# A change to a kernel

A Trainium2 kernel in raw Bass. Each change is traced through the code before it is run; then its result is given, and at the end why.

## The inputs

From the reference program:

~~~python
D_MODEL = 1024
BATCH = 1
SEQ = 1024
DEPTH = 1
DEC_BATCH = 8
DEC_SEQ = 4
PAST_LEN = 1024
PAGE_SIZE = 128
HEAD_DIM = 64
A_HEADS = 8
A_KV_HEADS = 2
A_GROUP = A_HEADS // A_KV_HEADS
IDX_HEADS = 8
IDX_DIM = 64
TOPK_MAX = 256
B_HEADS = 4
N_GROUPS = 3
DILATED_GROUPS = ((128, 1), (512, 4), (2048, 16))
MEM_TOKENS = 256
MEM_HEADS = 4
D_FF = ((8 * D_MODEL // 3 + 255) // 256) * 256
ROPE_THETA = 10000.0
RMS_EPS = 1e-6
BLOCK_Q = 128
A_Q = A_HEADS * HEAD_DIM
A_KV = A_KV_HEADS * HEAD_DIM
IDX_Q = IDX_HEADS * IDX_DIM
B_W = B_HEADS * HEAD_DIM
MEM_W = MEM_HEADS * HEAD_DIM
IN_SPLITS = (A_Q, A_KV, A_KV, IDX_Q, IDX_DIM, IDX_HEADS) + (B_W,) * (3 * N_GROUPS) + (D_MODEL, D_MODEL)
D_IN = sum(IN_SPLITS)
SPLIT_OFFSETS = tuple(int(c) for c in np.cumsum(IN_SPLITS)[:-1])
ATTN_SCALE = HEAD_DIM ** -0.5
IDX_SCALE = (IDX_HEADS * IDX_DIM) ** -0.5
kernel_name = "hybrid_dsa_dilated_gated_decoder_step"
~~~

The reference program's inputs, by name, type and shape:

~~~text
x_prompt: float32 [1, 1024, 1024]
x_sample: float32 [8, 4, 1024]
mem_prompt: float32 [1, 256, 1024]
cache_attn_kv: float32 [1, 80, 128, 2, 2, 64]
cache_idx_k: float32 [1, 80, 128, 64]
cache_win1_kv: float32 [1, 8, 128, 2, 4, 64]
cache_win2_kv: float32 [1, 8, 512, 2, 4, 64]
cache_win3_kv: float32 [1, 8, 1024, 2, 4, 64]
cache_mem_kv: float32 [1, 8, 256, 2, 4, 64]
page_table: int32 [8, 8]
g_mix: float32 [1, 1024]
w_in: float32 [1, 1024, 5704]
w_br_a: float32 [1, 512, 1024]
w_br_b: float32 [1, 256, 1024]
w_out: float32 [1, 1024, 1024]
g_mem: float32 [1, 1024]
w_mem_q: float32 [1, 1024, 256]
w_mem_kv: float32 [1, 1024, 512]
w_mem_o: float32 [1, 256, 1024]
g_ffn: float32 [1, 1024]
w_ffn_in: float32 [1, 1024, 5632]
w_ffn_out: float32 [1, 2816, 1024]
g_final: float32 [1024]
~~~

## The kernel

This version passes the check below. Parts that the changes do not touch are left out, as marked.

~~~python
import numpy as np
import concourse.bass as bass
from concourse import mybir
from contextlib import ExitStack
F32 = mybir.dt.float32
F32R = mybir.dt.float32r
I32 = mybir.dt.int32
ALU = mybir.AluOpType
ACT = mybir.ActivationFunctionType
AX = mybir.AxisListType.X
P = 128
D = 1024
KC = D // P
SEQ = 1024
NT = SEQ // P
DB, DS = 8, 4
NS = DB * DS
T = SEQ + NS
TILES = NT + 1
TP = TILES * P
THIRD = T // 3
PAST, PAGE = 1024, 128
NPG = PAST // PAGE
HD = 64
AH, AKV = 8, 2
IH = 8
BH = 4
GROUPS = ((128, 1), (512, 4), (2048, 16))
MEMT = 256
# ... lines 30 to 36 stand in the diff
C_QA, C_KA, C_VA, C_QI, C_KI, C_WI = 0, 512, 640, 768, 1280, 1344
C_B = 1352
C_GATE = 3656
# ... lines 40 to 47 stand in the diff
    PROJ += [(f"b{_g}0", C_B + ZB * _g, 384, 6), (f"b{_g}1", C_B + ZB * _g + 384, 384, 2)]
GATES = [("gate", C_GATE + 384 * m, min(384, D_IN - C_GATE - 384 * m), 0) for m in range(6)]
COLS = PROJ + GATES
RAW = 2
NIDX = 2
STEPS = [(n, i, None) for n in range(len(PROJ)) for i in range(TILES)]
for _n in range(len(PROJ), len(COLS)):
    STEPS += [(_n, m, third) for m in range(COLS[_n][2] // P) for third in range(3)]
FIRST_STEP = [min(s for s, st in enumerate(STEPS) if st[0] == n) for n in range(len(COLS))] + [len(STEPS)]
SEL_TILES = list(range(TOPK // P, NT))
PAIRS = [(i, hp) for i in reversed(SEL_TILES) for hp in range(IH // 2)]
PAIR_AT = {FIRST_STEP[NIDX] + 1 + p: p for p in range(len(PAIRS))}
SAMPLE_FROM = FIRST_STEP[NIDX] + 2 + len(PAIRS)
PAGES_AT = {SAMPLE_FROM + 2 * b: b for b in range(DB + 1)}
SUM_AT = SAMPLE_FROM + 2 * DB + 2
EARLY = 8
GATE_FROM = FIRST_STEP[len(PROJ)]
WIN_UNITS = [(g, b) for g in range(3) for b in (0, 2, 4, 6, 1, 3, 5, 7)]
# ... lines 66 to 68 left out
for _u in range(len(WIN_UNITS)):
    LOADS_AT.setdefault(GATE_FROM + 3 * _u // 2 - 4, []).append(_u)
NEW_AT, LOGITS_AT, PROBS_AT = GATE_FROM + 24, GATE_FROM + 37, GATE_FROM + 40
READ_AT = {}
for _u in range(len(WIN_UNITS)):
    READ_AT.setdefault(GATE_FROM + 41 + 6 * _u // len(WIN_UNITS), []).append(_u)
TURNS = [s for s in range(FIRST_STEP[NIDX]) if STEPS[s][0] or STEPS[s][1] in SEL_TILES]
SEL_OFF = {}
_o = 0
for _i in SEL_TILES:
    SEL_OFF[_i] = _o
    _o += (_i + 1) * P
SEL_OFF["s"] = _o
NKS = PAST + NS
SEL_COLS = _o + NKS
def constants():
# ... lines 85 to 90 left out
    cos, sin = np.cos(ang).astype(np.float32), np.sin(ang).astype(np.float32)
    rope = np.zeros((TP, 2 * HD), np.float32)
# ... lines 93 to 110 left out
    win[:, 0:P] = np.where(np.arange(P)[None] >= qt[:, None], 0.0, NEG)
    same = qb[:, None] == b[None]
    win[:, 384:416] = np.where(same & (t[None] <= qt[:, None]), 0.0, NEG)
    win[:, 416:448] = win[:, 448:480] = np.where(same & (t[None] == qt[:, None]), 0.0, NEG)
# ... lines 115 to 117 left out
def alloc(nc, ctx):
    def sb(name, shape, dt=F32):
        return ctx.enter_context(nc.sbuf_tensor(name, shape, dt))
# ... lines 121 to 123 left out
    def sem(name):
        handles.append(nc.alloc_semaphore(name))
        return handles[-1]
# ... lines 127 to 130 left out
    ctx.callback(retire)
    return sb, ps, sem
def project_and_select(nc, d, sel, spare):
# ... lines 134 to 141 stand in the diff
        x_in = sb("x_in", [P, 2, D])
        gain = sb("gain", [P, D])
        stat = sb("stat", [P, TILES, 3])
# ... lines 145 to 158 stand in the diff
        w_rows = sb("w_rows", [P, 2])
        qis_row = sb("qis_row", [P, 2, HD])
# ... lines 161 to 167 stand in the diff
        v_new = relu[0:3 * NS, 3, 768:1024]
        q_exp = gain[:, 0:768].rearrange("p (g h e) -> p g h e", g=3, h=BH)
        q_near_t = ki_t[:, 0:768].rearrange("p (g c r) -> p g c r", g=3, c=2)
        k_new_t = ki_t[:, 768:960].rearrange("p (g c r) -> p g c r", g=3, c=2)
        q_near_row = ki_t[:, 960:1152].rearrange("p (g e) -> p g e", g=3)
        win = flat_rope[:, 0:512]
# ... lines 174 to 182 stand in the diff
        pz = ps("pz", [P, 2, 512])
        pt = ps("pt", [P, 2, 512])
        big = ps("big", [P, 2, 1024])
# ... lines 186 to 200 left out
        s_pad = sem("s_pad")
        s_z = sem("s_z")
        s_zev = sem("s_zev")
        s_pool = sem("s_pool")
        s_rot = sem("s_rot")
        s_store = [sem(f"s_store{u}") for u in range(3)]
# ... lines 207 to 213 stand in the diff
        s_pages = sem("s_pages")
        s_row = sem("s_row")
        s_kpage = [sem(f"s_kpage{u}") for u in range(2)]
# ... lines 217 to 220 left out
        s_qst = sem("s_qst")
        s_qstev = sem("s_qstev")
        s_wsel = sem("s_wsel")
# ... lines 224 to 230 stand in the diff
        s_new = sem("s_new")
        s_mul = sem("s_mul")
        s_half = sem("s_half")
# ... lines 234 to 246 left out
        s_ptev = sem("s_ptev")
        s_clear = sem("s_clear")
        s_read = sem("s_read")
# ... lines 250 to 256 stand in the diff
            else:
                sp.wait_ge(s_kpt, b - 1)
            for j in range(NPG):
                pg = sp.value_load(pages[0:1, b * NPG + j:b * NPG + j + 1], min_val=0, max_val=d["n_phys"] - 1)
                sp.dma_start(ki_page[:, b % 2, j, :], d["cache_idx_k"][bass.ds(pg, 1), :, :].rearrange("a p e -> (a p) e")).then_inc(s_kpage[b % 2], 16)
        def unit_rows(g, b):
            c = d["cache_win"][g][b]
            if g == 0:
                return c[0:P, :].unsqueeze(1)
# ... lines 266 to 272 stand in the diff
        def rows(i):
            return (i * P, NS if i == NT else P)
        def stores(s):
# ... lines 276 to 284 left out
            def add(dst, a, b):
                out.append((dst, z[0:r, u, a:b]))
            if kind == "qi" and samp:
                add(d["z_qi"][:, 0:256], 0, 256)
            if kind == "qki":
                add(d["new_idx_k_sample"] if samp else d["new_idx_k_prompt"][r0:r0 + r, :], 256, 320)
                if samp:
                    add(d["z_qi"][:, 256:512], 0, 256)
                    out.append((d["z_wi"], wi[0:NS, NT, :]))
# ... lines 294 to 316 left out
        stored, count = [], [0, 0, 0]
        for s in range(len(STEPS)):
            count[s % 3] += 16 * len(stores(s))
            stored.append(count[s % 3])
        stored_all = list(count)
        dots = [(i, 2 * hp + e) for i, hp in PAIRS for e in range(2)]
        with nc.Block() as block:
            @block.sync
            def _(sp):
# ... lines 326 to 338 left out
                def load_near(u):
                    g, b = WIN_UNITS[u]
                    if u == 0:
                        sp.wait_ge(s_ssum, 3)
                        sp.wait_ge(s_sdot, DB)
                    if b == 0:
                        e = FIRST_STEP[4 + 2 * g] + NT
                        sp.wait_ge(s_store[e % 3], stored[e])
                    if u >= 3:
                        sp.wait_ge(s_logit, u - 2)
                    sp.dma_start(q_near[:, u % 3, :], d["z_qb"][g][b * DS:(b + 1) * DS, :].rearrange("t c -> (t c)").partition_broadcast(P)).then_inc(s_near[u % 3], 16)
                    if u >= 2:
                        sp.wait_ge(s_mul, u - 1)
                    src = unit_rows(g, b)
                    sp.dma_start(k_near[0:WIN_KEYS[g], u % 2, 0:WIN_RES[g] * 256].rearrange("p (r c) -> p r c", c=256),
                                 src[:, :, 0:256]).then_inc(s_knear[u % 2], 16)
                def load_new():
# ... lines 356 to 362 left out
                    for g in range(3):
                        new = d["z_b"][g][SEQ:T, :]
# ... lines 365 to 367 left out
                def load_values(u):
                    g, b = WIN_UNITS[u]
                    if u == 2:
                        sp.wait_ge(s_mul, len(WIN_UNITS))
# ... lines 372 to 382 left out
                sp.dma_start(rope[:, :, :], d["rope"].rearrange("(i p) c -> p i c", p=P)).then_inc(s_const, 16)
                sp.dma_start(tri[:, :], d["tri_idx"]).then_inc(s_const, 16)
                sp.dma_start(new_idx[:, :], d["new_idx"]).then_inc(s_const, 16)
                sp.dma_start(row_sel[:, :, :], d["row_sel"].rearrange("p (a c) -> p a c", a=2)).then_inc(s_const, 16)
# ... lines 387 to 396 left out
                last = FIRST_STEP[NIDX] - 1
# ... lines 398 to 400 left out
                for u in range(2):
                    sp.dma_start(w_rows[:, u:u + 1], zw[u].unsqueeze(1)).then_inc(s_row, 16)
# ... lines 403 to 424 left out
            def _(act):
# ... lines 426 to 432 left out
                def norm_stat(i):
                    r0, r = rows(i)
                    act.wait_ge(s_x[i % 2], 16 * (i // 2 + 1))
                    act.activation(relu[0:r, i % 2, :], x_in[0:r, i % 2, :], ACT.Square, accum_out=stat[0:r, i, 0:1]).then_inc(s_ssq, 1)
# ... lines 437 to 440 left out
                def hi_norm(i):
                    r0, r = rows(i)
                    act.wait_ge(s_xt, i + 1)
                    for u in range(2):
                        a = act.activation(n_hi[:, 4 * u:4 * u + 4, r0:r0 + r], big[:, i % 2, 512 * u:512 * u + 512].rearrange("p (k c) -> p k c", c=P)[:, :, 0:r], ACT.Copy)
                    a.then_inc(s_nhi, 1)
                def evac(s):
# ... lines 448 to 451 left out
                        act.wait_ge(s_store[u], stored[s - 3])
                    if third is not None:
                        act.activation(z[:, u, 0:THIRD], pz[:, s % 2, 0:THIRD], ACT.Sigmoid).then_inc(s_zev, 1)
# ... lines 455 to 461 stand in the diff
                    if s not in TURNS:
                        return
# ... lines 464 to 467 left out
                    if n == 0:
                        q0 = c0 - 2 * P
                        act.activation(qi_t[:, 0:2, q0:q0 + P], pt[:, q % 2, 0:256].rearrange("p (a c) -> p a c", a=2), ACT.Copy).then_inc(s_ztev, 1)
                    else:
                        if i in SEL_TILES:
                            q0 = c0 - 2 * P
                            act.activation(qi_t[:, 2:4, q0:q0 + P], pt[:, q % 2, 0:256].rearrange("p (a c) -> p a c", a=2), ACT.Copy)
                        act.activation(ki_t[:, c0:c0 + P], pt[:, q % 2, 256:384], ACT.Copy).then_inc(s_ztev, 1)
                def store(s):
# ... lines 477 to 481 left out
                    if COLS[n][0] == "qki":
                        act.wait_ge(s_wi, i + 1)
                    for dst, src in stores(s):
                        act.dma_start(dst, src).then_inc(s_store[s % 3], 16)
                def step(s):
                    n, i, _ = STEPS[s]
                    k = s - FIRST_STEP[n]
                    last = FIRST_STEP[n + 1] - FIRST_STEP[n] - 1
# ... lines 490 to 517 left out
                def relu_pair(p):
                    i, hp = PAIRS[p]
                    n = (i + 1) * P
                    for e in range(2):
                        j = 2 * p + e
                        act.wait_ge(s_dot, p + 1)
                        if j >= 4:
                            act.wait_ge(s_acc, j - 3)
                        act.activation(relu[:, j % 4, 0:n], big[:, e, 0:n], ACT.Relu).then_inc(s_relu, 1)
# ... lines 527 to 558 left out
                def relu_past(u):
                    act.wait_ge(s_sdot, 4 * u + 4)
                    act.wait_ge(s_acc, len(dots))
                    act.activation(srelu[:, u, 0:PAST], big[:, u, :], ACT.Relu).then_inc(s_srelu, 1)
                for s in range(FIRST_STEP[NIDX], len(STEPS)):
                    n, i, third = STEPS[s]
                    k = s - FIRST_STEP[n]
                    last = FIRST_STEP[n + 1] - FIRST_STEP[n] - 1
# ... lines 567 to 592 left out
                    if SUM_AT <= s < SUM_AT + 3:
# ... lines 594 to 596 left out
                        act.activation(sel[0:NS, o:o + THIRD], pt[0:NS, 1, 0:THIRD], ACT.Copy).then_inc(s_scs, 1)
# ... lines 598 to 604 left out
                act.wait_ge(s_read, len(WIN_UNITS))
# ... lines 606 to 614 left out
            def _(pool):
# ... lines 616 to 621 left out
                done = [0]
                def rotate(s):
                    n, i, _ = STEPS[s]
                    nh = COLS[n][3]
                    u = s % 3
# ... lines 627 to 649 stand in the diff
                for s in range(FIRST_STEP[len(PROJ)]):
                    n, i, _ = STEPS[s]
                    if i == 3:
# ... lines 653 to 656 left out
                def products(u):
                    g, b = WIN_UNITS[u]
# ... lines 659 to 674 left out
                for n in range(len(PROJ) + 1, len(COLS) + 1):
                    for j in range(2):
# ... lines 677 to 680 left out
                        if n == len(COLS) - 1 and j == 0:
                            pool.wait_ge(s_logit, len(WIN_UNITS))
                            pool.memset(flat_relu[:, 0:2368], 0.0).then_inc(s_clear, 1)
# ... lines 684 to 690 left out
            def _(dve):
                own = [0]
                def chain(ins):
                    own[0] += 1
                    ins.then_inc(s_dve, 1)
                    dve.wait_ge(s_dve, own[0])
# ... lines 697 to 700 left out
                def normed(i):
                    r0, r = rows(i)
                    dve.wait_ge(s_sqrt, i + 1)
                    chain(dve.reciprocal(stat[0:r, i, 0:1], stat[0:r, i, 1:2]))
                    dve.scalar_tensor_tensor(out=x_in[0:r, i % 2, :], in0=x_in[0:r, i % 2, :], scalar=stat[0:r, i, 0:1],
                                             in1=gain[0:r, :], op0=ALU.mult, op1=ALU.mult).then_inc(s_xn, 1)
                def lo_norm(i):
                    r0, r = rows(i)
                    dve.wait_ge(s_nhi, i + 1)
                    for u in range(2):
                        a = dve.tensor_tensor(n_lo[:, 4 * u:4 * u + 4, r0:r0 + r],
                                              big[:, i % 2, 512 * u:512 * u + 512].rearrange("p (k c) -> p k c", c=P)[:, :, 0:r],
                                              n_hi[:, 4 * u:4 * u + 4, r0:r0 + r].bitcast(F32), ALU.subtract)
# ... lines 714 to 719 left out
                for i in range(TILES):
                    lo_norm(i)
                    if i + 2 < TILES:
# ... lines 723 to 730 stand in the diff
                    acc = sel[:, SEL_OFF[i]:SEL_OFF[i] + n]
                    for e in range(2):
# ... lines 733 to 784 stand in the diff
                                      AX, ALU.add).then_inc(s_logit, 1)
                    if u == 6:
                        dve.wait_ge(s_new, 16 * 11)
# ... lines 788 to 791 left out
                for g in range(3):
                    c, w = P * g, WIN_KEYS[g]
                    dve.tensor_tensor_reduce(out=probs[:, c:c + w], in0=pt[:, 0, c:c + w], in1=win[:, c:c + w], scale=-ATT_SCALE, scalar=3.0e38,
                                             op0=ALU.add, op1=ALU.min, accum_out=st[:, 0, g:g + 1])
                    c = 384 + NS * g
                    t = dve.tensor_tensor_reduce(out=probs[:, c:c + NS], in0=pt[:, 0, c:c + NS], in1=win[:, c:c + NS], scale=-ATT_SCALE,
                                                 scalar=3.0e38, op0=ALU.add, op1=ALU.min, accum_out=st[:, 1, g:g + 1])
                chain(t)
                dve.tensor_tensor(st[:, 2, :], st[:, 0, :], st[:, 1, :], ALU.min).then_inc(s_soft, 1)
                dve.wait_ge(s_soft, 1)
                chain(dve.tensor_reduce(st[:, 7, 0:1], st[:, 2, :], AX, ALU.min))
                dve.tensor_tensor(st[:, 5, :], st[:, 7, 0:1].broadcast_to([P, 3]), st[:, 2, :], ALU.subtract).then_inc(s_diff, 1)
                dve.wait_ge(s_e, 1)
                chain(dve.tensor_tensor(st[:, 8, :], st[:, 3, :], st[:, 4, :], ALU.add))
                dve.wait_ge(s_w, 1)
                chain(dve.tensor_tensor(st[:, 9, :], st[:, 8, :], st[:, 6, :], ALU.mult))
                chain(dve.tensor_reduce(st[:, 7, 1:2], st[:, 9, :], AX, ALU.add))
                chain(dve.reciprocal(st[:, 7, 2:3], st[:, 7, 1:2]))
                chain(dve.tensor_scalar(st[:, 10, :], st[:, 6, :], st[:, 7, 2:3], None, ALU.mult))
# ... lines 811 to 817 left out
            def _(pe):
# ... lines 819 to 863 left out
                pe.wait_ge(s_pad, 1)
# ... lines 865 to 875 left out
                def dot_pair(p):
# ... lines 877 to 881 left out
                    for c in range(0, n, 512):
                        w = min(512, n - c)
                        for e in range(2):
                            lo = e * HD
# ... lines 886 to 944 left out
                def turn_logits():
                    pe.wait_ge(s_logit, len(WIN_UNITS))
# ... lines 947 to 1024 left out
def attend_window(nc, d, km_t, vm):
    ctx = ExitStack()
    with ctx:
        sb, ps, sem = alloc(nc, ctx)
# ... lines 1029 to 1078 left out
        with nc.Block() as block:
            @block.sync
            def _(sp):
# ... lines 1082 to 1094 left out
                for half, kept in enumerate((k_row, vm)):
                    for i in range(2):
                        sp.wait_ge(s_side, SIDE_OF[("z", i, half)])
                        sp.dma_start(d["new_mem_kv"][i * P:(i + 1) * P, 256 * half:256 * half + 256], kept[:, i, :]).then_inc(s_new, 16)
# ... lines 1099 to 1197 left out
            def _(pe):
# ... lines 1199 to 1205 left out
                def logits(j):
# ... lines 1207 to 1211 left out
                    for h in range(BH):
                        lo = (h % 2) * HD
# ... lines 1214 to 1276 left out
UNITS_TO = [sum(1 for u in UNITS if u[0] < i) for i in range(NT + 1)]
# ... lines 1278 to 1284 left out
def fill_aux():
# ... lines 1286 to 1288 left out
    first = [("k", 0, 0), ("k", 1, 0), ("q", 0, 0), ("q", 0, 1)]
# ... lines 1290 to 1307 left out
    for i in range(NT):
        done = UNITS_TO[i + 1] - 1 + (4 if i < NT - 1 else 3)
# ... lines 1310 to 1322 left out
def attend_sparse(nc, d, sel, oa, kv_pages, early):
    ctx = ExitStack()
    with ctx:
        sb, ps, sem = alloc(nc, ctx)
# ... lines 1327 to 1329 left out
        first = sb("first_a", [P, 2 * P])
# ... lines 1331 to 1389 left out
        with nc.Block() as block:
            @block.sync
            def _(sp):
# ... lines 1393 to 1411 left out
                sp.dma_start(early["ident"][:, :], d["ident"]).then_inc(s_early, 16)
                sp.dma_start(early["hmask"][:, :], d["head_mask"]).then_inc(s_early, 16)
                sp.dma_start(early["row_exp"][:, :, :], d["row_exp"].rearrange("r (u c) -> r u c", u=2)).then_inc(s_early, 16)
                sp.dma_start(early["q_row"][:, :, :], d["z_qa"].rearrange("r c -> (r c)").rearrange("(u p e) -> p u e", u=2, e=HD)).then_inc(s_early, 16)
                sp.dma_start(early["k_new"][:, :], new[:, 512:640]).then_inc(s_early, 16)
                sp.wait_ge(s_set, 1)
                sp.dma_start(early["v_new"][0:NS, :], new[:, 640:768]).then_inc(s_early, 16)
# ... lines 1419 to 1421 left out
            def _(act):
# ... lines 1423 to 1453 left out
                def exp(k):
# ... lines 1455 to 1458 left out
                    act.activation(e_t[:, k % NE, :], p_s[:, k % 2, :], ACT.Exp, scale=ATT_SCALE).then_inc(s_exp, 1)
# ... lines 1460 to 1516 left out
            def _(dve):
                def take(t):
# ... lines 1519 to 1534 left out
                    if kind == "q":
                        lo = q_st[HD:P, i % 3, 4 * c:4 * c + 4, :]
                        dve.tensor_tensor(lo, src[HD:P, :, :], lo.bitcast(F32), ALU.subtract).then_inc(s_tD, 1)
# ... lines 1538 to 1550 left out
                def row_max(i, h):
                    t = TILE[i]
                    n = (t + 1) * P
                    for c in range((t + 4) // 4):
# ... lines 1555 to 1559 left out
                        dve.tensor_tensor_reduce(out=unused[:, x % 2, 0:w], in0=p_m[:, x % 2, 0:w], in1=bias, scale=-1.0, scalar=3.0e38,
                                                 op0=ALU.add, op1=ALU.min, accum_out=out).then_inc(s_mxD, 1)
# ... lines 1562 to 1569 left out
                dve.tensor_copy(first[:, P:2 * P], cur[:, :]).then_inc(s_first, 1)
# ... lines 1571 to 1696 left out
def attend_sample_a(nc, d, sel, oa, ob, kv_pages, spare, early):
    ctx = ExitStack()
    with ctx:
        sb, ps, sem = alloc(nc, ctx)
        ident, hmask, row_exp, q_row, k_new, v_new, pages = (early[x] for x in ("ident", "hmask", "row_exp", "q_row", "k_new", "v_new", "pages"))
        cb = sb("cb", [P, 3, NT, OBW])
        low = sb("low", [P, NT, 2, BH])
# ... lines 1704 to 1734 left out
        s_pad = sem("b_pad")
# ... lines 1736 to 1758 left out
        with nc.Block() as block:
# ... lines 1760 to 1778 left out
            def _(act):
                act.activation(ob[0][:, :, SEQ:T], spare[:, 0:2 * NS].rearrange("p (c r) -> p c r", c=2), ACT.Copy).then_inc(s_obs, 1)
# ... lines 1781 to 1802 left out
                def exps(u):
                    act.wait_ge(s_sm, u + 1)
                    act.activation(probs[:, 0:NKS], probs[:, 0:NKS], ACT.Exp, scale=-1.0, bias=st[:, u, 0:1],
                                   accum_out=st[:, u, 1:2]).then_inc(s_exp, 1)
# ... lines 1807 to 1821 left out
                act.activation(oa[0][:, :, SEQ:T], p_n[:, 0:4 * NS].rearrange("p (a c) -> p a c", a=4), ACT.Copy).then_inc(s_ohi, 1)
            @block.gpsimd
            def _(pool):
                pool.memset(probs[:, NKS:9 * P], 0.0).then_inc(s_pad, 1)
# ... lines 1826 to 1836 left out
            def _(dve):
                own = [0]
                def chain(ins):
                    own[0] += 1
                    ins.then_inc(s_dv, 1)
                    dve.wait_ge(s_dv, own[0])
# ... lines 1843 to 1865 left out
                def soft(u):
# ... lines 1867 to 1871 left out
                    dve.tensor_reduce(st[:, u, 0:1], probs[:, 0:NKS], AX, ALU.min).then_inc(s_sm, 1)
# ... lines 1873 to 1906 left out
            def _(pe):
                pe.wait_ge(s_pad, 1)
# ... lines 1909 to 2003 left out
class InverseRoot:
# ... lines 2005 to 2027 left out
    def vector_mean(self, dve):
# ... lines 2029 to 2031 left out
        dve.tensor_scalar(self.st[0:NS, 0, NT:TILES], sums[0:NS, NT:TILES, 0], 1.0 / D, EPS, ALU.mult, ALU.add).then_inc(self.s_mean, 1)
    def vector_column(self, dve):
        dve.wait_ge(self.s_root, 1)
        dve.reciprocal(self.st[:, 2, 0:NT], self.st[:, 1, 0:NT])
        dve.reciprocal(self.st[0:NS, 2, NT:TILES], self.st[0:NS, 1, NT:TILES]).then_inc(self.s_col, 1)
    def scalar_root(self, act):
        act.wait_ge(self.s_mean, 1)
        act.activation(self.st[:, 1, 0:NT], self.st[:, 0, 0:NT], ACT.Sqrt)
        act.activation(self.st[0:NS, 1, NT:TILES], self.st[0:NS, 0, NT:TILES], ACT.Sqrt).then_inc(self.s_root, 1)
# ... lines 2041 to 2045 left out
def merge(nc, d, oa, ob, h_t, n, inv, w_first, gains):
    ctx = ExitStack()
    with ctx:
        sb, ps, sem = alloc(nc, ctx)
# ... lines 2050 to 2056 left out
        acc = inv
# ... lines 2058 to 2078 left out
        s_acc = sem("e_acc")
# ... lines 2080 to 2083 left out
        with nc.Block() as block:
            @block.sync
            def _(sp):
# ... lines 2087 to 2126 left out
                sp.wait_ge(s_xt, TILES)
# ... lines 2128 to 2133 left out
            def _(act):
# ... lines 2135 to 2146 left out
                for s, (m, t) in enumerate(steps):
# ... lines 2148 to 2152 left out
                    else:
# ... lines 2154 to 2156 left out
                        if m == KC:
                            act.activation(acc[:, t * THIRD:(t + 1) * THIRD], h, ACT.Square).then_inc(s_sq, 1)
                        else:
                            if q >= 6:
                                act.wait_ge(s_acc, q - 5)
# ... lines 2162 to 2165 left out
            def _(pool):
                for q in range(3, NBR):
                    t = q % 3
                    pool.wait_ge(s_sq, q + 1)
                    if q >= 6:
                        pool.wait_ge(s_acc, q - 5)
                    a = acc[:, t * THIRD:(t + 1) * THIRD]
                    pool.tensor_tensor(a, a, sq[:, t, :], ALU.add).then_inc(s_acc, 1)
# ... lines 2174 to 2249 left out
def attend_mem(nc, d, km_t, vm, h_t, n, inv_in, inv_out, w_first, w_first_r, gains, kept):
    ctx = ExitStack()
    with ctx:
        sb, ps, sem = alloc(nc, ctx)
# ... lines 2254 to 2259 left out
        om = [sb(f"om_{x}", [P, 2, T], F32R) for x in ("hi", "lo")]
# ... lines 2261 to 2275 left out
        acc = inv_out
# ... lines 2277 to 2287 left out
        s_pad = sem("f_pad")
# ... lines 2289 to 2310 left out
        s_max = sem("f_max")
# ... lines 2312 to 2325 left out
        s_acc = sem("f_acc")
# ... lines 2327 to 2332 left out
        root = InverseRoot("f_n", sem, inv_in, p_x, [p_t[:, 0, :], p_t[:, 1, :]], ones, ident, sb("root7", [P, 3, TILES]))
# ... lines 2334 to 2342 left out
        with nc.Block() as block:
# ... lines 2344 to 2362 left out
            def _(act):
# ... lines 2364 to 2369 left out
                def high(j):
                    x = slice(THIRDS[j] * THIRD, (THIRDS[j] + 1) * THIRD)
                    for k in range(KC):
                        if j == 0 and k == 4:
                            split_hi(1)
                        act.activation(n[0][:, k, x], h_t[:, k, x], ACT.Copy, scale=gains[:, 0, k:k + 1]).then_inc(s_hi, 1)
# ... lines 2376 to 2389 left out
                act.activation(probs_s[:, :], p_x[:, 256:512], ACT.Exp, scale=ATT_SCALE, bias=st[:, 1:2], accum_out=st[:, 2:3]).then_inc(s_se, 1)
# ... lines 2391 to 2407 left out
                for it in range(LAST):
# ... lines 2409 to 2415 left out
                    if 0 <= i < NT:
# ... lines 2417 to 2419 left out
                        for h in range(BH):
                            e = act.activation(probs[:, i % 2, h * 256:(h + 1) * 256], p_s[:, (i + 1) % 2 * 2 + h % 2, h // 2 * 256:h // 2 * 256 + 256], ACT.Exp,
                                               scale=ATT_SCALE, bias=top[:, i % 2, h:h + 1], accum_out=den[:, i % 4, h:h + 1])
# ... lines 2423 to 2437 left out
                for s, (m, t) in enumerate(outs):
# ... lines 2439 to 2441 left out
                    act.activation(n[0][:, m, x], h, ACT.Copy, scale=gains[:, 1, m:m + 1]).then_inc(s_nhi, 1)
                    if m == 0:
                        act.activation(acc[:, x], h, ACT.Square).then_inc(s_sq, 1)
                    elif (m, t) not in sums:
                        act.activation(kept[m - KC + KEPT][:, 0:wide[t]], h, ACT.Square).then_inc(s_sq, 1)
                    else:
                        c = sums[(m, t)]
                        if c >= 3:
                            act.wait_ge(s_acc, c - 2)
                        act.activation(sq[:, c % 3, 0:wide[t]], h, ACT.Square).then_inc(s_sq, 1)
            @block.gpsimd
            def _(pool):
                pool.memset(q_bd[:, :, :], 0.0).then_inc(s_pad, 1)
                pool.wait_ge(s_g, DB)
                pool.memset(probs_st[:, :, :], 0.0).then_inc(s_clear, 1)
                for s, (m, t) in enumerate(outs):
                    if (m, t) in sums:
                        c = sums[(m, t)]
                        pool.wait_ge(s_sq, s + 1)
                        if c:
                            pool.wait_ge(s_acc, c)
                        pool.tensor_tensor(acc[:, part[t]], acc[:, part[t]], sq[:, c % 3, 0:wide[t]], ALU.add).then_inc(s_acc, 1)
            @block.vector
            def _(dve):
# ... lines 2466 to 2469 left out
                def low(j):
# ... lines 2471 to 2489 left out
                dve.wait_ge(s_pad, 1)
# ... lines 2491 to 2516 left out
                for it in range(LAST):
# ... lines 2518 to 2533 left out
                    if i < NT:
# ... lines 2535 to 2537 left out
                        dve.tensor_reduce(rden[:, i % 2, :].rearrange("p (a c) -> p c a", a=2),
                                          p_s[:, (i + 1) % 2 * 2:(i + 1) % 2 * 2 + 2, :].rearrange("p a (c k) -> p a c k", c=2), AX, ALU.max).then_inc(s_max, 1)
                        dve.wait_ge(s_max, i + 1)
# ... lines 2541 to 2568 left out
            def _(pe):
# ... lines 2570 to 2643 left out
                for it in range(LAST):
                    i = it
                    if i < NT:
# ... lines 2647 to 2649 left out
                        for h in range(BH):
                            lo = h % 2 * HD
# ... lines 2652 to 2706 left out
HALF, QUART = T // 2, T // 4
# ... lines 2708 to 2782 left out
def feed_forward(nc, d, h_t, n, n_raw, inv, w_first, w_first_r, gains, products):
    ctx = ExitStack()
    with ctx:
        sb, ps, sem = alloc(nc, ctx)
# ... lines 2787 to 2798 left out
        root = InverseRoot("g_r", sem, inv, p_t[:, 0, :], [p_t[:, 1, :], p_t[:, 0, :]], ones, ident, sb("root8", [P, 3, TILES]))
# ... lines 2800 to 2841 left out
        def taken(f, name):
# ... lines 2843 to 2868 left out
        with nc.Block() as block:
            @block.sync
            def _(sp):
# ... lines 2872 to 2906 left out
                for u in range(3):
                    sp.wait_ge(s_out[u], 16 * ((TILES + 2 - u) // 3))
# ... lines 2909 to 2944 left out
            def _(act):
                def high(f, name):
# ... lines 2947 to 2951 left out
                def high_mix(name):
                    at = 4 * RAW_ORDER.index(name)
                    for k in range(4):
                        act.wait_ge(s_traw, at + k + 1)
                        scale = gain(k) if name == "T1" else 1.0
                        act.activation(strip(0, name, k), strip_raw(name, k), ACT.Copy, scale=scale).then_inc(s_thi, 1)
# ... lines 2958 to 2977 left out
                def square(i):
                    r = norm_rows_of(i)
                    act.wait_ge(s_t, i + 1)
                    act.activation(norm_row(4)[0:r, :, :], turned(i)[0:r, :, :], ACT.Square, accum_out=stat[0:r, i, 0:1]).then_inc(s_sq, 1)
# ... lines 2982 to 2984 left out
                    act.activation(stat[0:r, i, 2:3], stat[0:r, i, 0:1], ACT.Sqrt, scale=1.0 / D, bias=eps[0:r, :]).then_inc(s_root, 1)
                for k in range(4):
                    act.activation(strip_raw("T3", k), h_of(k, 1), ACT.Copy, scale=gain(k)).then_inc(s_b12, 1)
# ... lines 2988 to 3023 left out
            def _(dve):
                def low(f, name):
# ... lines 3026 to 3243 left out
            def _(pe):
                def bank_read(f, name):
                    if (f, name) in READ_FIRST:
                        pe.wait_ge(*taken(*READ_FIRST[(f, name)]))
# ... lines 3248 to 3301 left out
                for c, (p, fs) in enumerate(CHUNKS):
# ... lines 3303 to 3307 left out
                    for u, f in enumerate(fs):
                        name, k, _ = g_strip(th, f)
                        b_hi, b_lo = strip(0, name, k), strip(1, name, k)
                        for x in range(CHAINS_TO[p], CHAINS_TO[p + 1]):
# ... lines 3312 to 3314 left out
                            elif f == 0 and x % 2 == 0:
                                pe.wait_ge(*taken(*LAST_IN[out_bank(x) // 2]))
                            cols = slice((u * len(ms) + m - ms[0]) * P, (u * len(ms) + m - ms[0] + 1) * P)
                            for y, (a, b) in enumerate(((o_hi(c, w), b_hi), (o_hi(c, w), b_lo), (o_lo(c, w), b_hi))):
                                last = pe.matmul(p_c[:, out_bank(x), 0:QUART], a[:, cols], b[:, q * QUART:(q + 1) * QUART],
# ... lines 3320 to 3328 left out
def run_phases(nc, d):
    d["g_s"] = nc.dram_tensor("g_s", (DFF, T), F32).ap()
    with ExitStack() as outer:
        def on(stack, name, shape, dt=F32, side="left"):
            return stack.enter_context(nc.sbuf_tensor(name, shape, dt, side=side))
        with ExitStack() as mixers:
            with ExitStack() as choice:
                sel = on(choice, "sel", [P, SEL_COLS], side="right")
# ... lines 3337 to 3344 left out
                early = {x: on(choice, f"{x}_early", shape, side="right") for x, shape in
# ... lines 3346 to 3351 left out
            n_raw, n_lo = same_place(nc, outer, "n_t_lo", [P, KC, T], side="right")
# ... lines 3353 to 3403 left out
def kernel(**inputs):
# ... lines 3405 to 3409 left out
    arrays, a, o = {}, {}, {}
# ... lines 3411 to 3419 left out
~~~

## The check

Each version is built for the chip and then run in the instruction-level simulator with its race detector on. The run must end, and the outputs must be finite and agree with the reference within bounds. A version can fail by a data race, a semaphore race, a deadlock, NaN or inf, wrong values, a read of memory that it has not written, or a refusal by the build. The simulator fills memory that was never written with NaN and refuses most reads of bytes that still belong to an earlier tile.

## Change 1, to the kernel above

~~~diff
--- before.py
+++ after.py
@@ -30,7 +30,9 @@
 DFF = 2816
 FC = DFF // P
 TOPK = 256
-ROUNDS = TOPK // 8
+ROUNDS = 32
+BIT = [-1.0] + [float(1 << b) for b in range(30, -1, -1)]
+NEXT_BIT = [1 << b for b in range(30, -1, -1)] + [0]
 EPS = 1e-6
 ATT_SCALE = HD ** -0.5
 IDX_SCALE = (IH * HD) ** -0.5
@@ -40,8 +42,6 @@
 D_IN = 5704
 ZB = 768
 MASKED = -1.0e38
-PICKED = -3.0e38
-PICKED_BELOW = -2.0e38
 NEG = -1.0e30
 PROJ = [("qi", C_QI, 256, 4), ("qki", C_QI + 256, 328, 5), ("a0", 0, 384, 6), ("a1", 384, 384, 4)]
 for _g in range(3):
@@ -134,8 +134,8 @@
     ctx = ExitStack()
     with ctx:
         sb, ps, sem = alloc(nc, ctx)
-        n_all = [sb(f"n_{x}", [P, KC * T + TP - T], F32R) for x in ("hi", "lo")]
-        n_hi, n_lo = [x[:, 0:KC * T].rearrange("p (k t) -> p k t", t=T) for x in n_all]
+        n_all = sb("n_hilo", [P, 2 * KC * T + TP - T], F32R)
+        n_hi, n_lo = [n_all[:, x * KC * T:(x + 1) * KC * T].rearrange("p (k t) -> p k t", t=T) for x in range(2)]
         w_raw = sb("w_raw", [P, RAW, 4, 384])
         w_hi = sb("w_hi", [P, 2, KC, 384], F32R)
         w_lo = sb("w_lo", [P, 2, KC, 384], F32R)
@@ -145,14 +145,16 @@
         ident = sb("ident1", [P, P])
         rope = sb("rope", [P, TILES, 2 * HD])
         z = sb("z", [P, 3, 384])
-        rot = sb("rot", [P, 2, 384])
+        rot = sb("rot", [P, 384])
         tri = spare
         qi_t = sb("qi_t", [P, 4, (NT - 2) * P])
         ki_t = sb("ki_t", [P, TP])
         wi = sb("wi", [P, TILES, IH])
-        wi_s = sb("wi_s", [P, TILES, IH])
         relu = sb("relu", [P, 4, D])
-        m8 = sb("m8", [P, 3, 8])
+        n_ge = sb("n_ge", [P, 2, 3])
+        trial = sb("trial", [P, 2, 3], I32)
+        step_bits = sb("step_bits", [P, 2, 3], I32)
+        unread = [sb(f"unread_{x}", [P, w], mybir.dt.uint8) for x, w in enumerate((NKS, 7 * P))]
         pages = sb("pages", [1, DB * NPG], I32)
         new_idx = sb("new_idx", [NS, NS])
         row_sel = sb("row_sel", [P, 2, NS])
@@ -161,7 +163,7 @@
         qis_t = sb("qis_t", [HD, 2, P])
         ki_page = gain[:, :].rearrange("p (u j e) -> p u j e", u=2, j=NPG)
         kis_t = x_in[0:HD, :, :]
-        flat_relu, flat_qi, flat_rope, flat_rot = [x[:, :, :].rearrange("p a b -> p (a b)") for x in (relu, qi_t, rope, rot)]
+        flat_relu, flat_qi, flat_rope = [x[:, :, :].rearrange("p a b -> p (a b)") for x in (relu, qi_t, rope)]
         q_near = relu
         k_near = x_in
         k_new = relu[0:NS, 3, 0:3 * 256].rearrange("p (g c) -> p g c", g=3)
@@ -174,9 +176,11 @@
         probs = flat_rope[:, 512:1024]
         hmask = flat_rope[:, 1024:1024 + AKV + BH]
         st = flat_rope[:, 1032:1032 + 36].rearrange("p (a b) -> p a b", b=3)
-        probs_new = flat_rot[0:3 * NS, 0:P]
+        probs_new = rot[0:3 * NS, 0:P]
         spread = [flat_relu[:, 0:256], flat_relu[:, 256:1312], flat_relu[:, 1312:2368]]
         o_row = flat_rope[:, 512:768]
+        tied = flat_relu[:, 2112:2112 + NKS // 2].bitcast(mybir.dt.bfloat16)
+        ranks = flat_relu[:, 2640:2640 + NKS]
         logit_t = flat_qi[:, 2048:2048 + 3 * P].rearrange("p (g c) -> p g c", c=P)
         v_near = [flat_qi[:, 0:1024], flat_qi[:, 1024:2048], x_in[:, 0, :], x_in[:, 1, :]]
         srelu = relu[:, :, :].rearrange("p a b -> p (a b)")[:, 0:2 * NKS].rearrange("p (u c) -> p u c", u=2)
@@ -207,7 +211,6 @@
         s_zt = sem("s_zt")
         s_ztev = sem("s_ztev")
         s_wi = sem("s_wi")
-        s_wis = sem("s_wis")
         s_dot = sem("s_dot")
         s_relu = sem("s_relu")
         s_acc = sem("s_acc")
@@ -224,7 +227,10 @@
         s_ssum = sem("s_ssum")
         s_snew = sem("s_snew")
         s_scs = sem("s_scs")
-        s_max = sem("s_max")
+        s_count = sem("s_count")
+        s_bits = sem("s_bits")
+        s_trial = sem("s_trial")
+        s_tie = sem("s_tie")
         s_near = [sem(f"s_near{u}") for u in range(3)]
         s_knear = [sem(f"s_knear{u}") for u in range(2)]
         s_vnear = [sem(f"s_vnear{u}") for u in range(4)]
@@ -250,7 +256,6 @@
         s_orow = sem("s_orow")
         s_ocol = sem("s_ocol")
         s_spare = sem("s_spare")
-        s_rep = sem("s_rep")
         def load_pages(sp, b):
             if b < 2:
                 sp.wait_ge(s_xn, TILES)
@@ -266,7 +271,8 @@
             v = c.rearrange("(j r) c -> j r c", r=GROUPS[g][1])
             return v[:, 0:DS, :]
         def tokens(x, k, i):
-            return n_all[x][:, k * T + i * P:k * T + i * P + P]
+            first = (x * KC + k) * T + i * P
+            return n_all[:, first:first + P]
         def w_half(n, j):
             _, c0, nc_, _ = COLS[n]
             return d["w_in"][0, 4 * P * j:4 * P * (j + 1), c0:c0 + nc_].rearrange("(k p) c -> p k c", p=P)
@@ -455,7 +461,7 @@
                         return
                     w = COLS[n][2]
                     if COLS[n][0] == "qki":
-                        act.activation(wi[:, i, :], pz[:, s % 2, 320:328], ACT.Copy).then_inc(s_wi, 1)
+                        act.activation(wi[:, i, :], pz[:, s % 2, 320:328], ACT.Copy, scale=IDX_SCALE).then_inc(s_wi, 1)
                         w = 320
                     act.activation(z[:, u, 0:w], pz[:, s % 2, 0:w], ACT.Copy).then_inc(s_zev, 1)
                 def evac_t(s):
@@ -627,23 +633,26 @@
                     pool.wait_ge(s_zev, s + 1)
                     if s:
                         pool.wait_ge(s_rot, s)
-                    zh = z[:, u, 0:nh * HD].rearrange("p (h a e) -> p h a e", h=nh, a=2)
-                    a = rot[:, 0, 0:nh * HD].rearrange("p (h e) -> p h e", h=nh)
-                    b = rot[:, 1, 0:nh * HD].rearrange("p (h a e) -> p h a e", h=nh, a=2)
+                    whole = z[:, u, 0:nh * HD]
+                    zh = whole.rearrange("p (h a e) -> p h a e", h=nh, a=2)
+                    b = rot[:, 0:nh * HD].rearrange("p (h a e) -> p h a e", h=nh, a=2)
                     cos = rope[:, i, 0:HD].unsqueeze(1).broadcast_to([P, nh, HD])
                     nsin = rope[:, i, HD:HD + 32].unsqueeze(1).broadcast_to([P, nh, 32])
                     psin = rope[:, i, HD + 32:2 * HD].unsqueeze(1).broadcast_to([P, nh, 32])
-                    pool.tensor_tensor(a, z[:, u, 0:nh * HD].rearrange("p (h e) -> p h e", h=nh), cos, ALU.mult)
                     pool.tensor_tensor(b[:, :, 0, :], zh[:, :, 1, :], nsin, ALU.mult)
                     pool.tensor_tensor(b[:, :, 1, :], zh[:, :, 0, :], psin, ALU.mult).then_inc(s_pool, 1)
                     done[0] += 1
                     pool.wait_ge(s_pool, done[0])
-                    add = pool.tensor_tensor(z[:, u, 0:nh * HD], rot[:, 0, 0:nh * HD], rot[:, 1, 0:nh * HD], ALU.add)
+                    pool.tensor_tensor(whole.rearrange("p (h e) -> p h e", h=nh), whole.rearrange("p (h e) -> p h e", h=nh), cos, ALU.mult).then_inc(s_pool, 1)
+                    done[0] += 1
+                    pool.wait_ge(s_pool, done[0])
                     if COLS[n][0] == "qki":
-                        add = pool.tensor_tensor(z[:, u, 320:384], rot[:, 0, 256:320], rot[:, 1, 256:320], ALU.add)
+                        pool.tensor_tensor(z[:, u, 320:384], z[:, u, 256:320], rot[:, 256:320], ALU.add).then_inc(s_pool, 1)
+                        done[0] += 1
+                        pool.wait_ge(s_pool, done[0])
+                    add = pool.tensor_tensor(whole, whole, rot[:, 0:nh * HD], ALU.add)
                     add.then_inc(s_rot, 1)
-                pool.memset(n_all[0][:, KC * T:].bitcast(F32), 0.0)
-                pool.memset(n_all[1][:, KC * T:].bitcast(F32), 0.0).then_inc(s_pad, 1)
+                pool.memset(n_all[:, 2 * KC * T:].bitcast(F32), 0.0).then_inc(s_pad, 1)
                 split_lo(0, 0)
                 split_lo(0, 1)
                 pool.wait_ge(s_const, 16 * 4)
@@ -723,8 +732,6 @@
                         mean(i + 2)
                         normed(i + 2)
                 dve.wait_ge(s_wi, TILES)
-                dve.tensor_scalar(wi_s[:, :, :], wi[:, :, :], IDX_SCALE, None, ALU.mult).then_inc(s_wis, 1)
-                dve.wait_ge(s_wis, 1)
                 def weigh(p):
                     i, hp = PAIRS[p]
                     n = (i + 1) * P
@@ -733,52 +740,103 @@
                         j, h = 2 * p + e, 2 * hp + e
                         dve.wait_ge(s_relu, j + 1)
                         if h == 0:
-                            dve.tensor_scalar(acc, relu[:, j % 4, 0:n], wi_s[:, i, h:h + 1], None, ALU.mult).then_inc(s_acc, 1)
+                            dve.tensor_scalar(acc, relu[:, j % 4, 0:n], wi[:, i, h:h + 1], None, ALU.mult).then_inc(s_acc, 1)
                         else:
                             dve.wait_ge(s_acc, j)
-                            dve.scalar_tensor_tensor(out=acc, in0=relu[:, j % 4, 0:n], scalar=wi_s[:, i, h:h + 1], in1=acc,
+                            dve.scalar_tensor_tensor(out=acc, in0=relu[:, j % 4, 0:n], scalar=wi[:, i, h:h + 1], in1=acc,
                                                      op0=ALU.mult, op1=ALU.add).then_inc(s_acc, 1)
                     if hp == IH // 2 - 1:
                         diag = sel[:, SEL_OFF[i] + i * P:SEL_OFF[i] + (i + 1) * P]
                         dve.wait_ge(s_acc, 2 * p + 2)
                         chain(dve.tensor_tensor(diag, diag, tri[:, :], ALU.add))
-                taken = [0]
-                def best(group, rnd):
-                    arrays = [(NS, SEL_OFF["s"], NKS) if key == "s" else (P, SEL_OFF[key], (key + 1) * P) for key in group]
-                    for u, (r, o, n) in enumerate(arrays):
-                        if rnd:
-                            dve.wait_ge(s_rep, taken[0] - len(group) + 1 + u)
-                        dve.max(out=m8[0:r, u, :], in_=sel[0:r, o:o + n]).then_inc(s_max, 1)
-                    for u, (r, o, n) in enumerate(arrays):
-                        dve.wait_ge(s_max, taken[0] + u + 1)
-                        dve.match_replace(out=sel[0:r, o:o + n], in_to_replace=m8[0:r, u, :], in_values=sel[0:r, o:o + n],
-                                          imm_value=PICKED).then_inc(s_rep, 1)
-                    taken[0] += len(group)
-                    if rnd == ROUNDS - 1:
-                        dve.wait_ge(s_rep, taken[0])
-                        for r, o, n in arrays:
-                            dve.tensor_scalar(sel[0:r, o:o + n], sel[0:r, o:o + n], PICKED_BELOW, NEG, ALU.is_gt, ALU.mult)
+                counted, tested, tried, wrote = [0], [0], [0], [0, 0]
+                pending, kept = {}, []
+                def arrays(group):
+                    return [(u, NS, SEL_OFF["s"], NKS) if key == "s" else (u, P, SEL_OFF[key], (key + 1) * P) for u, key in enumerate(group)]
+                def count(lane, group):
+                    for u, r, o, n in arrays(group):
+                        if u == 0:
+                            dve.wait_ge(s_trial, tried[0])
+                        x = u % 2
+                        if wrote[x]:
+                            dve.wait_ge(s_count, wrote[x])
+                        dve.tensor_scalar(unread[x][0:r, 0:n], sel[0:r, o:o + n], trial[0:r, lane, u:u + 1].bitcast(F32), 0.0,
+                                          ALU.is_ge, ALU.add, accum_out=n_ge[0:r, lane, u:u + 1]).then_inc(s_count, 1)
+                        counted[0] += 1
+                        wrote[x] = counted[0]
+                    pending[lane] = counted[0]
+                def next_trial(lane, group, rnd):
+                    w = len(group)
+                    dve.wait_ge(s_count, pending[lane])
+                    tried[0] += 1
+                    dve.tensor_scalar(step_bits[:, lane, 0:w], n_ge[:, lane, 0:w], TOPK - 0.5, BIT[rnd], ALU.is_lt, ALU.mult).then_inc(s_bits, 1)
+                    tested[0] += 1
+                    dve.wait_ge(s_bits, tested[0])
+                    dve.scalar_tensor_tensor(out=trial[:, lane, 0:w], in0=step_bits[:, lane, 0:w], scalar=NEXT_BIT[rnd], in1=trial[:, lane, 0:w],
+                                             op0=ALU.bitwise_xor, op1=ALU.bitwise_xor).then_inc(s_trial, 1)
+                def begin(lane):
+                    tried[0] += 1
+                    dve.memset(trial[:, lane, :], 0).then_inc(s_trial, 1)
+                def keep_best(lane, group):
+                    for u, r, o, n in arrays(group):
+                        x = sel[0:r, o:o + n]
+                        edge = trial[0:r, lane, u:u + 1].bitcast(F32)
+                        tie, rank = tied[0:r, 0:n], ranks[0:r, 0:n]
+                        dve.wait_ge(s_trial, tried[0])
+                        dve.wait_ge(s_tie, len(kept))
+                        dve.wait_ge(s_count, counted[0])
+                        dve.tensor_scalar(unread[0][0:r, 0:n], x, edge, 0.0, ALU.is_gt, ALU.add, accum_out=n_ge[0:r, lane, u:u + 1]).then_inc(s_count, 1)
+                        counted[0] += 1
+                        wrote[0] = counted[0]
+                        dve.tensor_scalar(tie, x, edge, None, ALU.is_equal).then_inc(s_bits, 1)
+                        tested[0] += 1
+                        dve.wait_ge(s_bits, tested[0])
+                        dve.wait_ge(s_count, counted[0])
+                        chain(dve.tensor_tensor_scan(out=rank, data0=tie, data1=tie, initial=n_ge[0:r, lane, u:u + 1], op0=ALU.add, op1=ALU.bypass))
+                        dve.tensor_scalar(x, x, edge, NEG, ALU.is_lt, ALU.mult)
+                        chain(dve.scalar_tensor_tensor(out=rank, in0=rank, scalar=TOPK + 0.5, in1=tie, op0=ALU.is_gt, op1=ALU.mult))
+                        dve.scalar_tensor_tensor(out=x, in0=rank, scalar=NEG, in1=x, op0=ALU.mult, op1=ALU.min).then_inc(s_tie, 1)
+                        kept.append(u)
                 dve.wait_ge(s_const, 16 * 4)
                 for p in range(EARLY):
                     weigh(p)
                 dve.wait_ge(s_row, 64)
                 for u in range(2):
-                    last = dve.tensor_scalar(row_sel[:, u, :], row_sel[:, u, :], w_rows[:, u:u + 1], IDX_SCALE, ALU.mult, ALU.mult)
+                    last = dve.tensor_scalar(row_sel[:, u, :], row_sel[:, u, :], w_rows[:, u:u + 1], None, ALU.mult)
                 last.then_inc(s_wsel, 1)
+                high, middle, low = (7, 6), (5, 4), (3, 2, "s")
+                early = len(PAIRS) - EARLY
+                begin(0)
                 for p in range(EARLY, len(PAIRS)):
+                    count(0, high)
                     weigh(p)
-                    best((7, 6), p - EARLY)
-                for rnd in range(len(PAIRS) - EARLY, ROUNDS):
-                    best((7, 6), rnd)
-                for rnd in range(ROUNDS):
-                    best((5, 4), rnd)
+                    next_trial(0, high, p - EARLY)
+                begin(1)
+                for rnd in range(early, ROUNDS):
+                    count(0, high)
+                    if rnd > early:
+                        next_trial(1, middle, rnd - early - 1)
+                    count(1, middle)
+                    next_trial(0, high, rnd)
+                next_trial(1, middle, ROUNDS - early - 1)
+                keep_best(0, high)
+                begin(0)
                 dve.wait_ge(s_scs, 3)
                 new = sel[0:NS, SEL_OFF["s"] + PAST:SEL_OFF["s"] + NKS]
                 chain(dve.tensor_tensor(new, new, new_idx[:, :], ALU.add))
-                for rnd in range(ROUNDS - len(WIN_UNITS)):
-                    best(("s", 3, 2), rnd)
+                for rnd in range(ROUNDS - early, ROUNDS):
+                    count(1, middle)
+                    if rnd > ROUNDS - early:
+                        next_trial(0, low, rnd - (ROUNDS - early) - 1)
+                    count(0, low)
+                    next_trial(1, middle, rnd)
+                next_trial(0, low, early - 1)
+                keep_best(1, middle)
+                for rnd in range(early, ROUNDS):
+                    count(0, low)
+                    next_trial(0, low, rnd)
+                keep_best(0, low)
                 for u, (g, b) in enumerate(WIN_UNITS):
-                    best(("s", 3, 2), ROUNDS - len(WIN_UNITS) + u)
                     w = WIN_KEYS[g]
                     dve.wait_ge(s_quart, u + 1)
                     dve.tensor_reduce(logit_t[0:w, g, b * 16:b * 16 + 16], q_near[0:w, u % 3, :].rearrange("p (r e) -> p r e", e=HD)[:, :, 0:16],
~~~

### Trace

1. Hunks, in the order of the diff.
- Constants: `ROUNDS = 32`, `BIT` (32 entries) and `NEXT_BIT` (32 entries) appear. `PICKED` and `PICKED_BELOW` go.
- `n_hi` and `n_lo` become two halves of one `n_all`. `rot` shrinks to one plane.
- `wi_s` and `m8` go. `n_ge`, `trial`, `step_bits` and `unread` arrive.
- `tied` and `ranks` are views on `flat_relu`: columns 2112 to 2640 and 2640 to 3696.
- `s_wis`, `s_max` and `s_rep` go. `s_count`, `s_bits`, `s_trial` and `s_tie` arrive.
- `tokens` gets a new index. `IDX_SCALE` moves into the evacuation of `wi`.
- `rotate` multiplies by cos in place. The pad is one memset.
- The DVE selection changes from max/replace to a bitwise threshold search plus `keep_best`, all run before the window units.

2. `n_all` and `tokens`. T = 1056, so for x=0, k=7, i=8 the slice starts at 7*1056+1024 = 8416 and ends at 8544. Its last 96 columns lie in `n_lo` chunk 0, tokens 0 to 95. Do they hold finite data? `lo_norm(0)` writes them before tile NT's own low half. They feed only output rows 32 to 127 of the tile, which are padding. For x=1, k=7 the slice ends at 16896+96, which the memset covers. The PE waits on `s_nlo` are left out, so the finiteness of the columns in `n_lo` rests on them.

3. Scale. `wi` now carries `IDX_SCALE`. `z_wi` is stored from it, and `w_rows` reads it back. `row_sel` lost its `IDX_SCALE` factor, so the scale is applied once on each path. `wait_ge(s_wi, TILES)` still covers the reads in `weigh`.

4. `rotate`. The two sin products read `zh` and write `rot`, with a wait on `s_pool`. Then `whole` is multiplied by cos, with another wait. For "qki", `z[320:384]` = `z[256:320]` + `rot[256:320]` is formed before `whole` is overwritten, with a wait. The final add raises `s_rot`. Each step reads only completed bytes, and the next step waits `s_rot >= s`. The values match the old ones.

5. Search arithmetic. Round 0 has trial 0.0. If fewer than 256 values are >= 0, step = -1 and trial becomes 0xFFFFFFFF ^ 0x40000000 = 0xBFFFFFFF, about -2.0; otherwise it is 0x40000000 = 2.0. Round 1 uses BIT 2^30 to undo and NEXT_BIT 2^29. Round 31 uses BIT 1 and NEXT_BIT 0. For negatives, clearing a bit raises the value, so the order is right. Tile 2 row 0 has 257 valid keys, so the threshold never reaches the masked -1e38. Every BIT is a power of two or -1, exact in fp32. The Trainium skill says that bit-vector mode takes an immediate as a raw 32-bit pattern, which suits `NEXT_BIT`.

6. Ordering inside the search. `count` waits `s_trial >= tried` at u=0, and `wrote[x]` guards each `unread` buffer; the low group's u=2 reuses buffer 0 and waits on u=0's number. `next_trial` waits `pending[lane]`, then `s_bits`. `begin(0)` after `keep_best(0, high)` rewrites trial only after the chained waits there. Rounds: high gets 16 early and 16 more; middle gets 0 to 15, then 16 to 31; low gets 0 to 15, then 16 to 31. All are complete.

7. Is every byte that `next_trial` reads written? It reads `n_ge[:, lane, 0:w]` on all 128 partitions. For low, w=3 and column 2 is "s", whose `accum_out` writes `n_ge[0:NS, ...]`, rows 0 to 31. No added line writes rows 32 to 127 of column (0, 2), and the name is new, so no unchanged line can. The read therefore meets the NaN fill. The compare `is_lt` turns NaN into 0, so step_bits is 0 and no NaN travels; `trial` in those rows is never used by a count. This is a weakness: it fails only if the simulator objects to the operand itself.

8. `keep_best` values. The count of > edge seeds the scan, ties add one each, rank > 256.5 drops surplus ties, and x < edge becomes NEG. That keeps exactly 256. `tied` is bf16 with 0 and 1, `ranks` is fp32. The second in-place update of x follows a completed later DVE instruction, so x is ready. Values close correctly.

9. Who else owns `flat_relu` 2112 to 3696? `srelu` covers 0 to 2112 and stays clear. Prompt `relu` writes are all consumed by `weigh` before the first `keep_best`. `q_near = relu`, however, and `q_near[:, u % 3, :]` for u=2 is flat columns 2048 to 3071, on all partitions. That includes all of `tied` and 432 columns of `ranks`.

10. Is that DMA held until `keep_best` is finished? In `load_near`, u=0 waits `s_ssum` 3 and `s_sdot` 8. u=2 has b=4, so no store wait. `if u >= 3: sp.wait_ge(s_logit, u - 2)` does not apply at u=2. The `s_mul` wait comes after the q_near DMA. So the printed waits order it after the PE's sample sums and the projections' progress, not after any `keep_best`.

11. Could another chain carry the order? DVE itself waits `s_scs` 3 after `keep_best(0, high)`, which orders the other way. `keep_best(1, middle)` and `keep_best(0, low)` raise only `s_count`, `s_bits`, `s_dve` and `s_tie`. Of these, three are new and no hunk adds a wait outside DVE. The first older cross-engine signal after them is `s_logit` 1, after window unit 0, and the load for u=2 does not wait for it. The old `best` never touched `relu`, so the old waits sufficed. The sp loop that issues the loads is left out, but its lines are unchanged.

12. Consequence. sp's write of `relu[:, 2, :]` and DVE's write and read of `tied` and `ranks` have no order. By time, the search may end before step `GATE_FROM - 1`, but a race detector asks for a semaphore path, not a lucky schedule. `k_new` (flat 3072 to 3839, rows 0 to 31) also overlaps `ranks`; its waits are left out.

13. Space. The old selection buffers `wi_s`, `m8` and half of `rot` free about 1.9 KB per partition. `unread` takes 1056+896 bytes plus small tensors, so growth is near nil.

14. Weighing. The arithmetic, the rotation and the semaphore counts hold. The unordered pair on `relu` columns 2112 to 3071 is the leading fault, present on every schedule as a missing order. The unwritten `n_ge` rows are second, masked by the comparison. The forecast is a data race between the `q_near` load of unit 2 and the tie scratch of `keep_best`.

Verdict before the run: it fails with a data race (chance of passing: 17 in 100).

### Result

The version read memory that it had not written, or went out of bounds.

~~~text
RuntimeError: Attempt to read data for sbuf tensor n_ge (id: 23) accessed memory that's partially uninitialized
~~~

## Trying a fix

Step 7 found this: `n_ge[:, lane, 0:w]` is read over 128 rows with w = 3, while "s" writes only its NS = 32. The repair initialises every row before counting. Steps 9 to 12's `q_near` race, which this stop would hide, also gets its missing `s_tie` wait.

~~~diff
--- before.py
+++ after.py
@@ -353,4 +353,6 @@
                     if u >= 3:
                         sp.wait_ge(s_logit, u - 2)
+                    if u == 2:
+                        sp.wait_ge(s_tie, 7)
                     sp.dma_start(q_near[:, u % 3, :], d["z_qb"][g][b * DS:(b + 1) * DS, :].rearrange("t c -> (t c)").partition_broadcast(P)).then_inc(s_near[u % 3], 16)
                     if u >= 2:
@@ -807,4 +809,5 @@
                 high, middle, low = (7, 6), (5, 4), (3, 2, "s")
                 early = len(PAIRS) - EARLY
+                chain(dve.memset(n_ge[:, :, :], 0.0))
                 begin(0)
                 for p in range(EARLY, len(PAIRS)):
~~~

The chained memset finishes before any count, so the 96 spare rows hold 0.0; no count uses their trials. `s_tie` reaches 2 + 2 + 3 = 7 without unit 2, so the new wait should not deadlock: unit 3 already waits for `s_logit` 1, which follows every `keep_best`. No space is added. The remaining risk is an overlap or a wrong value behind the first stop, likely in left-out waits; a pass is more likely than not. Chance of passing: 75 in 100.

The patched version passed the check.

The pass confirms the first repair: the `n_ge` columns are written before any count. They are defined and the selection is unchanged, so that fault is cured. By the printed lines, the `s_tie` wait supplies the order missing in steps 9 to 12: count 7 marks the last tie work. It also holds whatever sp issues after it until then. The lines from which sp calls `load_near` are left out, so it is not shown that no other wait already gave this order. No run tested the wait alone; nothing ran on a chip.

## Why change 1 failed

The deciding rule is the stated check's: an operand that a DVE instruction reads may not include bytes that nothing wrote, whatever becomes of the result. Before the change, `best` took `m8[0:r, u, :]`, so the rows read were the rows written.

By the code, a chip would not be harmed by this read: the leftover values reach only `step_bits` and `trial` in rows 32 to 127 of that column, while `count` and `keep_best` take `trial[0:r, ...]`. The memset therefore changes no output; it defines the bytes for the check.

The trace in hindsight. Step 7 found the exact read, then discounted it: "it fails only if the simulator objects to the operand itself." The check already lists a read of unwritten memory as a failure. Step 14 wrongly ranked it second as "masked by the comparison". The printed order also puts it early: `next_trial(0, low, 0)` runs before `keep_best(1, middle)` and `keep_best(0, low)`.

The race of steps 9 to 12 was not what the first run reported. Its reasoning stands on the printed waits: the `q_near` load of u = 2 covers `tied` and 432 columns of `ranks`, with no printed wait on the tie work. The patched version closes it with the wait for 7, the number of arrays that `keep_best` handles. No run shows whether the detector would have reported it.

Step 11's "no hunk adds a wait outside DVE" is false as written: the hunk in `rotate` adds two lines `pool.wait_ge(s_pool, done[0])`. Neither waits on a semaphore that `keep_best` raises, so they do not give the order in question.

To carry over. When arrays with fewer rows are batched with full ones and a later instruction reads all their columns on all partitions, check that each column was written on every partition read; a result that is never used does not excuse the read under this check.
